# A change to a kernel

A Trainium2 kernel in Tile for eight cores. Each change is traced through the code before it is run; then its result is given, and at the end why.

## The inputs

From the reference program:

~~~python
D_MODEL = 2048
BATCH = 1
SEQ = 1024
DEPTH = 1
D_MIX = D_MODEL
D_HGRN = D_MIX // 2
D_GLA = D_MIX - D_HGRN
HGRN_DK = 128
HGRN_HEADS = D_HGRN // HGRN_DK
HGRN_DV = D_HGRN // HGRN_HEADS
GLA_HEADS = 4
GLA_DK_TOTAL = D_GLA // 2
GLA_DK = GLA_DK_TOTAL // GLA_HEADS
GLA_DV = D_GLA // GLA_HEADS
GLA_GATE_RANK = 16
GLA_GATE_TAU = 16.0
PLE_DIM = 256
CHUNK = 64
EPS = 1e-6
IN_SPLITS = [D_HGRN, D_HGRN, D_HGRN, D_HGRN,
             GLA_DK_TOTAL, GLA_DK_TOTAL, D_GLA, D_GLA,
             GLA_GATE_RANK]
D_IN = sum(IN_SPLITS)
kernel_name = "hgrn2_gla_parallel_heads_ple"
_drawn_inputs = setup_float32
def setup_float32(seed: int = 0) -> dict:
    key = jax.random.key(0)
    ks = jax.random.split(key, 16)
    f32 = jnp.float32
    nrm = lambda k, shape, s: (jax.random.normal(k, shape, f32) * s)
    gain = lambda k, shape: 1.0 + 0.02 * jax.random.normal(k, shape, f32)
    return {
        "x": jax.random.normal(ks[0], (BATCH, SEQ, D_MODEL), f32),
        "p": jax.random.normal(ks[1], (DEPTH, BATCH, SEQ, PLE_DIM), f32),
        "norm_mix_w": gain(ks[2], (DEPTH, D_MODEL)),
        "w_in": nrm(ks[3], (DEPTH, D_MODEL, D_IN), D_MODEL ** -0.5),
        "hgrn_lb": nrm(ks[4], (DEPTH + 1, D_HGRN), 0.1),
        "gla_gate_w2": nrm(ks[5], (DEPTH, GLA_GATE_RANK, GLA_DK_TOTAL), GLA_GATE_RANK ** -0.5),
        "gla_gate_b": nrm(ks[6], (DEPTH, GLA_DK_TOTAL), 0.01),
        "hgrn_norm_w": gain(ks[7], (DEPTH, D_HGRN)),
        "gla_norm_w": gain(ks[8], (DEPTH, D_GLA)),
        "w_out": nrm(ks[9], (DEPTH, D_MIX, D_MODEL), D_MIX ** -0.5),
        "ple_proj": nrm(ks[10], (DEPTH, PLE_DIM, D_MODEL), PLE_DIM ** -0.5),
        "ple_norm_w": gain(ks[11], (DEPTH, D_MODEL)),
        "ple_gate_norm_w": gain(ks[12], (DEPTH, D_MODEL)),
        "ple_gate_w": nrm(ks[13], (DEPTH, D_MODEL, D_MODEL), D_MODEL ** -0.5),
        "ple_gate_b": nrm(ks[14], (DEPTH, D_MODEL), 0.01),
        "final_norm_w": gain(ks[15], (D_MODEL,)),
    }
def setup_float32(seed=0):
    import zlib
    import numpy as np
    out = dict(_drawn_inputs(seed))
    spreads = {}
    factors = {'norm_mix_w': 3.28,
     'hgrn_lb': 8.0,
     'gla_gate_b': 30.002,
     'hgrn_norm_w': 86.989,
     'gla_norm_w': 91.462,
     'ple_norm_w': 200.0,
     'ple_gate_norm_w': 64.0,
     'ple_gate_b': 200.0,
     'final_norm_w': 20.712}
    for name, (base, spread) in spreads.items():
        noise = np.random.default_rng([zlib.crc32(name.encode()), seed]).standard_normal(out[name].shape)
        drawn = base * np.exp(spread * noise) if base else spread * noise
        out[name] = __import__('jax').numpy.asarray(drawn.astype(out[name].dtype))
    for name, factor in factors.items():
        out[name] = (out[name] * factor).astype(out[name].dtype)
    return out
def setup_inputs():
    return {k: jnp.asarray(v).astype(jnp.bfloat16) for k, v in setup_float32(0).items()}
~~~

## The kernel

This version passes the check below.

~~~python
from contextlib import ExitStack
import numpy as np
from concourse import bass, mybir
from concourse.libnrt import PhysicalAddress, get_dma_mask_from_physical, logical_to_physical_core_id
from concourse.kernels.custom_comms.operand import DstId, remote_transfer
BF = mybir.dt.bfloat16
F32 = mybir.dt.float32
U16 = mybir.dt.uint16
ACT = mybir.ActivationFunctionType
OP = mybir.AluOpType
AX = mybir.AxisListType
POOL = mybir.EngineType.Pool
SP = mybir.EngineType.SP
DVE = mybir.EngineType.DVE
PEE = mybir.EngineType.PE
RG = [list(range(8))]
D = 2048
KT = 16
EPS = 1e-6
SCALE = 128.0 ** -0.5
LEVELS = (2, 4, 8, 16, 32, 64)
T = 512
def input_shard_spec():
    return {}
def core_of(arm, r):
    pd = logical_to_physical_core_id(arm.logical - arm.logical % 8 + r, arm.node_id_4, trn_type="TRN2")
    return PhysicalAddress.from_phys(pd), get_dma_mask_from_physical(int(arm) % 128, pd)
def level_masks():
    j = np.arange(128)[:, None]
    i = np.arange(128)[None, :]
    ms = [((j // 2 == i // 2) & (j <= i))]
    for m in (2, 4, 8):
        ms.append((j // (2 * m) == i // (2 * m)) & (j % (2 * m) < m) & (i % (2 * m) >= m))
    return np.stack([m.astype(np.float32) for m in ms], 1)
def halves(t, m):
    v = t.rearrange("p (n two m) -> p n two m", two=2, m=m)
    return v[:, :, 0, :], v[:, :, 1, :]
def kernel(tc, ins, outs):
    nc = tc.nc
    V, S, G, PE = nc.vector, nc.scalar, nc.gpsimd, nc.tensor
    x, out, w_in = ins["x"][0], outs[0][0], ins["w_in"][0]
    pid = nc.partition_id()
    half = pid // 4
    hg = pid % 4
    with (
        tc.sbuf_pool(name="big", bufs=1) as big,
        tc.sbuf_pool(name="one", bufs=1) as one,
        tc.sbuf_pool(name="two", bufs=2) as two,
        tc.psum_pool(name="pacc", bufs=3) as pacc,
        tc.psum_pool(name="ptp", bufs=2) as ptp,
        tc.psum_pool(name="psc", bufs=3) as psc,
        ExitStack() as order,
    ):
        def acc(shape=(128, 512), dt=F32):
            return pacc.tile(list(shape), dt, name="acc", tag="acc")
        def tps(shape, dt=BF):
            return ptp.tile(list(shape), dt, name="tp", tag="tp")
        def scb(shape=(128, 4, 128), dt=F32):
            return psc.tile(list(shape), dt, name="sc", tag="sc")
        WH, WG, GAT = 0, 32768, 32768 + 25088
        wf, wq, wi, wz = [big.tile([128, KT, 256], BF, name=f"wh{i}", offset=WH + 8192 * i) for i in range(4)]
        gv = big.tile([128, KT, 272], BF, name="gv", offset=WG)
        gkw = big.tile([128, KT, 128], BF, name="gkw", offset=WG + 8704)
        gqw = big.tile([128, KT, 128], BF, name="gqw", offset=WG + 12800)
        gz = big.tile([128, KT, 256], BF, name="gz", offset=WG + 16896)
        xt = [big.tile([128, D], BF, name=f"xt{i}", offset=GAT + 4096 * i) for i in range(4)]
        xs = [big.tile([128, D], BF, name=f"xs{i}", offset=GAT + 16384 + 4096 * i) for i in range(2)]
        idf = big.tile([128, 128], F32, name="idf", offset=GAT + 24576)
        mkf = big.tile([128, 512], F32, name="mkf", offset=GAT + 25088)
        po = big.tile([128, 4, 256], BF, name="po", offset=GAT + 27136)
        scr = big.tile([128, 1024], BF, name="scr", offset=GAT + 29184)
        UT = GAT + 32768
        uT = big.tile([128, KT, T], BF, name="uT", offset=UT)
        def wload(dst, col, n):
            nc.sync.dma_start(out=dst, in_=w_in[:, bass.ds(col, n)].rearrange("(k p) c -> p k c", p=128))
        def xload(i):
            nc.sync.dma_start(out=xt[i][:], in_=x[bass.ds(half * 512 + i * 128, 128), :])
        ident_d = nc.inline_tensor(np.eye(128, dtype=np.float32), name="ident_f32")
        masks_d = nc.inline_tensor(level_masks().reshape(128, 512), name="masks_f32")
        warm = one.tile([1, 8], F32, name="warm")
        V.memset(warm[:], 0.0)
        S.activation(out=warm[:], in_=warm[:], func=ACT.Silu)
        xload(0)
        nc.scalar.dma_start(out=idf[:], in_=ident_d[:, :])
        rows = one.tile([16, 2, 128], BF, name="rows")
        w2 = one.tile([16, 128], BF, name="w2")
        def row(i, n, ap):
            nc.sync.dma_start(out=rows[i:i + n, 1, :], in_=ap.rearrange("(a p) -> a p", p=128))
        nc.scalar.dma_start(out=rows[:, 0, :], in_=ins["norm_mix_w"][0].rearrange("(a p) -> a p", p=128))
        wload(gv[:, :, 0:256], hg * 256 + 5120, 256)
        nc.sync.dma_start(out=gv[:, :, 256:272], in_=w_in[:, 7168:7184].rearrange("(k p) c -> p k c", p=128))
        xload(1)
        xload(2)
        xload(3)
        wload(wf[:], hg * 256 + 1024, 256)
        for a in range(2):
            row(4 + 2 * a, 2, ins["hgrn_lb"][a, bass.ds(hg * 256, 256)])
        row(8, 2, ins["hgrn_norm_w"][0, bass.ds(hg * 256, 256)])
        row(10, 2, ins["gla_norm_w"][0, bass.ds(hg * 256, 256)])
        row(12, 1, ins["gla_gate_b"][0, bass.ds(hg * 128, 128)])
        row(0, 4, ins["ple_gate_norm_w"][0, bass.ds(hg * 512, 512)])
        nc.sync.dma_start(out=w2[:], in_=ins["gla_gate_w2"][0, :, bass.ds(hg * 128, 128)])
        wload(wq[:], hg * 256, 256)
        wload(gkw[:], hg * 128 + 4608, 128)
        wload(gqw[:], hg * 128 + 4096, 128)
        nc.sync.dma_start(out=mkf[:], in_=masks_d[:, :])
        wload(wi[:], hg * 256 + 2048, 256)
        wload(wz[:], hg * 256 + 3072, 256)
        wload(gz[:], hg * 256 + 6144, 256)
        nc.sync.dma_start(out=po[:], in_=ins["p"][0, 0, bass.ds(half * 512, 512), :].rearrange("(b p) c -> p b c", p=128))
        plw = one.tile([128, 2, 512], BF, name="plw")
        nc.sync.dma_start(out=plw[:], in_=ins["ple_proj"][0, :, bass.ds(hg * 512, 512)].rearrange("(k p) c -> p k c", p=128))
        pnw = one.tile([128, 512], BF, name="pnw")
        nc.sync.dma_start(out=pnw[:], in_=ins["ple_norm_w"][0:1, bass.ds(hg * 512, 512)].to_broadcast((128, 512)))
        mhalf = one.tile([128, 4], F32, name="mhalf")
        G.memset(mhalf[:], -0.5)
        def rsqrt_into(dst, src):
            G.tensor_tensor(out=dst, in0=src, in1=mhalf[:, 0:src.shape[1]], op=OP.pow)
        ident = one.tile([128, 128], BF, name="ident")
        V.tensor_copy(out=ident[:], in_=idf[:])
        prf = one.tile([128, 32], F32, name="prf")
        def params(i, n):
            prp = tps((128, 16))
            PE.transpose(prp[:, 0:n], rows[0:n, i, :], ident[0:n, 0:n])
            V.tensor_copy(out=prf[:, 16 * i:16 * i + n], in_=prp[:, 0:n])
        params(0, 16)
        nmw, pgw, gb1 = prf[:, 0:16], prf[:, 16:20], prf[:, 28:29]
        vH = one.tile([128, 4, 256], BF, name="vH")
        vG = one.tile([128, 4, 256], BF, name="vG")
        sz = one.tile([128, 4, 512], BF, name="sz")
        st = one.tile([128, 4, 4], F32, name="st")
        def token_proj(i, w, c, n):
            ps = acc((128, n))
            for k in range(KT):
                PE.matmul(ps[:], lhsT=uT[:, k, i * 128:(i + 1) * 128], rhs=w[:, k, c:c + n], start=(k == 0), stop=(k == KT - 1))
            return ps
        def make_u(i):
            s_ = st[:, i, :]
            S.activation(out=scr[:], in_=xt[i][:, 0:1024], func=ACT.Square, accum_out=s_[:, 0:1])
            if i == 0:
                V.scalar_tensor_tensor(out=xs[1][:, 0:1024], in0=xt[i][:, 1024:2048], scalar=1.0, in1=xt[i][:, 1024:2048], op0=OP.mult, op1=OP.mult, accum_out=s_[:, 1:2])
            else:
                S.activation(out=scr[:], in_=xt[i][:, 1024:2048], func=ACT.Square, accum_out=s_[:, 1:2])
            V.tensor_add(out=s_[:, 2:3], in0=s_[:, 0:1], in1=s_[:, 1:2])
            V.tensor_scalar(out=s_[:, 2:3], in0=s_[:, 2:3], scalar1=1.0 / D, scalar2=EPS, op0=OP.mult, op1=OP.add)
            rsqrt_into(s_[:, 3:4], s_[:, 2:3])
            V.tensor_scalar(out=xs[i % 2][:], in0=xt[i][:], scalar1=s_[:, 3:4], scalar2=None, op0=OP.mult)
            for q2 in range(2):
                tp = scb((128, 8, 128), BF)
                for a in range(8):
                    k = q2 * 8 + a
                    PE.transpose(tp[:, a, :], xs[i % 2][:, k * 128:(k + 1) * 128], ident[:])
                V.tensor_tensor(out=uT[:, q2 * 8:q2 * 8 + 8, i * 128:(i + 1) * 128], in0=tp[:], in1=nmw[:, q2 * 8:q2 * 8 + 8, None].to_broadcast((128, 8, 128)), op=OP.mult)
        with tc.manual_schedule(engines={DVE, POOL}):
            for i in range(4):
                make_u(i)
        glr = one.tile([128, 4, 16], BF, name="glr")
        for i in range(4):
            ps = token_proj(i, gv, 0, 272)
            S.copy(out=vG[:, i, :], in_=ps[:, 0:256])
            S.copy(out=glr[:, i, :], in_=ps[:, 256:272])
        params(1, 13)
        dl = one.tile([128, 2], F32, name="dl")
        V.tensor_sub(out=dl[:], in0=prf[:, 20:22], in1=prf[:, 22:24])
        lb = one.tile([128, 2], F32, name="lb")
        S.activation(out=lb[:], in_=dl[:], func=ACT.Tanh, scale=0.5)
        V.tensor_scalar(out=lb[:], in0=lb[:], scalar1=0.5, scalar2=0.5, op0=OP.mult, op1=OP.add)
        c0 = one.tile([128, 2], F32, name="c0")
        V.tensor_scalar(out=c0[:], in0=lb[:], scalar1=0.5, scalar2=0.5, op0=OP.mult, op1=OP.add)
        c1 = one.tile([128, 2], F32, name="c1")
        V.tensor_scalar(out=c1[:], in0=lb[:], scalar1=-0.5, scalar2=0.5, op0=OP.mult, op1=OP.add)
        c1n = one.tile([128, 2], F32, name="c1n")
        V.tensor_scalar(out=c1n[:], in0=lb[:], scalar1=0.5, scalar2=-0.5, op0=OP.mult, op1=OP.add)
        nws = one.tile([128, 4], F32, name="nws")
        V.tensor_scalar(out=nws[:, 0:2], in0=prf[:, 26:28], scalar1=SCALE, scalar2=None, op0=OP.mult)
        V.tensor_scalar(out=nws[:, 2:4], in0=prf[:, 24:26], scalar1=SCALE, scalar2=None, op0=OP.mult)
        mk = one.tile([128, 4, 128], U16, name="mk")
        G.tensor_copy(out=mk[:].rearrange("p a b -> p (a b)"), in_=mkf[:])
        Kz = [[one.tile([128, T], BF, name=f"kz{i}{j}") for j in range(2)] for i in range(2)]
        for a in Kz:
            for b in a:
                G.memset(b[:], 0.0)
        Ab = [one.tile([128, 4, 128], BF, name=f"Ab{i}") for i in range(3)]
        for a in Ab:
            G.memset(a[:], 0.0)
        Qi = [one.tile([128, T], BF, name=f"Qi{i}") for i in range(3)]
        Sl = big.tile([128, 4, 512], F32, name="Sl", offset=WH + 16384)
        Sb = one.tile([128, 3, 512], BF, name="Sb")
        Sf = [one.tile([128, 256], BF, name=f"Sf{i}") for i in range(2)]
        Sin = [one.tile([128, 256], BF, name=f"Sin{i}") for i in range(2)]
        for s_ in Sin:
            G.memset(s_[:], 0.0)
        Pc = one.tile([128, 3, 4], F32, name="Pc")
        OFF = (256, 384, 0)
        DV = (128, 128, 256)
        def t16(name, bufs=2):
            return two.tile([128, T], BF, name=name, tag=name, bufs=bufs)
        def t32(name, bufs=2):
            return two.tile([128, T], F32, name=name, tag=name, bufs=bufs)
        def feat_proj(w, c):
            ps = acc()
            for k in range(KT):
                PE.matmul(ps[:], lhsT=w[:, k, c:c + 128], rhs=uT[:, k, :], start=(k == 0), stop=(k == KT - 1))
            return ps
        def ladder(hd, q, k, F, E, kz):
            kev, kod = Kz[kz]
            R = t32("R", 3)
            r = {}
            f0, f1 = halves(F[:], 1)
            r0, r1 = halves(R[:], 1)
            q0, q1 = halves(q[:], 1)
            k0, k1 = halves(k[:], 1)
            Q1 = t16("Q1")
            a0, a1 = halves(Q1[:], 1)
            G.memset(r1, 1.0)
            G.tensor_copy(out=halves(kev[:], 1)[0], in_=k0)
            G.tensor_copy(out=halves(kod[:], 1)[1], in_=k1)
            S.copy(out=a0, in_=q0)
            S.copy(out=r0, in_=f1)
            E.tensor_tensor(op=OP.mult, out=a1, in0=q1, in1=f1)
            E.tensor_tensor(op=OP.mult, out=f1, in0=f1, in1=f0)
            for m in LEVELS:
                X = t16(f"X{m}")
                x0, x1 = halves(X[:], m)
                f0, f1 = halves(F[:], m)
                r0, r1 = halves(R[:], m)
                q0, q1 = halves(q[:], m)
                k0, k1 = halves(k[:], m)
                n = T // (2 * m)
                E.tensor_tensor(op=OP.mult, out=x0, in0=k0, in1=r0)
                E.tensor_tensor(op=OP.mult, out=x1, in0=q1, in1=f1)
                E.tensor_tensor(op=OP.mult, out=r0, in0=r0, in1=f1[:, :, m - 1:m].to_broadcast((128, n, m)))
                E.tensor_tensor(op=OP.mult, out=f1, in0=f1, in1=f0[:, :, m - 1:m].to_broadcast((128, n, m)))
                r[m] = X
            Ks = t16("Ks")
            E.tensor_tensor(op=OP.mult, out=Ks[:], in0=k[:], in1=R[:])
            E.tensor_tensor(op=OP.mult, out=Qi[hd][:], in0=q[:], in1=F[:])
            E.tensor_copy(out=Pc[:, hd, 0:3], in_=F[:].rearrange("p (c t) -> p c t", t=128)[:, 0:3, 127])
            r.update(kev=kev, kod=kod, Q1=Q1, q=q, Ks=Ks, F=F)
            return r
        def state_gen(hd, r):
            dv = DV[hd]
            v = (vH[:, :, 0:128], vH[:, :, 128:256], vG[:])[hd]
            o = OFF[hd]
            kp = tps((128, 4, 128))
            for c in range(4):
                PE.transpose(kp[:, c, :], r["Ks"][:, c * 128:(c + 1) * 128], ident[:])
            kT = two.tile([128, 4, 128], BF, name="kT", tag="kT")
            S.copy(out=kT[:], in_=kp[:])
            yield
            yield
            for c2 in range(0, 4, 512 // dv):
                sp = scb((128, 512 // dv, dv))
                for c in range(c2, c2 + 512 // dv):
                    PE.matmul(sp[:, c - c2, :], lhsT=kT[:, c, :], rhs=v[:, c, :], start=True, stop=True)
                for c in range(c2, c2 + 512 // dv):
                    if c == 0:
                        V.tensor_copy(out=Sl[:, 0, o:o + dv], in_=sp[:, 0, :])
                    else:
                        V.scalar_tensor_tensor(out=Sl[:, c, o:o + dv], in0=Sl[:, c - 1, o:o + dv], scalar=r["F"][:, c * 128 + 127:c * 128 + 128], in1=sp[:, c - c2, :], op0=OP.mult, op1=OP.add)
                yield
            S.copy(out=Sf[0][:, o - 256:o - 256 + dv] if hd < 2 else Sf[1][:], in_=Sl[:, 3, o:o + dv])
            for c in (1, 2):
                V.tensor_mul(out=Pc[:, hd, c:c + 1], in0=Pc[:, hd, c:c + 1], in1=Pc[:, hd, c - 1:c])
        def carry(hd):
            o, dv = OFF[hd], DV[hd]
            si = Sin[1][:] if hd == 2 else Sin[0][:, o - 256:o - 256 + dv]
            for c in range(3):
                V.scalar_tensor_tensor(out=Sb[:, c, o:o + dv], in0=si, scalar=Pc[:, hd, c:c + 1], in1=Sl[:, c, o:o + dv], op0=OP.mult, op1=OP.add)
        def score_gen(hd, r):
            A = Ab[hd]
            ch = [slice(c * 128, (c + 1) * 128) for c in range(4)]
            for i, m in enumerate((1, 2, 4, 8)):
                ps = scb()
                for c in range(4):
                    if m == 1:
                        PE.matmul(ps[:, c, :], lhsT=r["kev"][:, ch[c]], rhs=r["Q1"][:, ch[c]], start=True, stop=False)
                        PE.matmul(ps[:, c, :], lhsT=r["kod"][:, ch[c]], rhs=r["q"][:, ch[c]], start=False, stop=True)
                    else:
                        PE.matmul(ps[:, c, :], lhsT=r[m][:, ch[c]], rhs=r[m][:, ch[c]], start=True, stop=True)
                V.copy_predicated(out=A[:], mask=mk[:, i:i + 1, :].to_broadcast((128, 4, 128)), data=ps[:])
                yield
            for m in (16, 32, 64):
                ps = scb()
                for c in range(4):
                    PE.matmul(ps[:, c, :], lhsT=r[m][:, ch[c]], rhs=r[m][:, ch[c]], start=True, stop=True)
                for b in range(0, 128, 2 * m):
                    S.copy(out=A[b:b + m, :, b + m:b + 2 * m], in_=ps[b:b + m, :, b + m:b + 2 * m])
                yield
        def feat_gen(w, c, done):
            ps = acc()
            for k in range(KT):
                PE.matmul(ps[:], lhsT=w[:, k, c:c + 128], rhs=uT[:, k, :], start=(k == 0), stop=(k == KT - 1))
                yield
            done(ps)
        def token_gen(i, w, n, done):
            ps = acc((128, n))
            for k in range(KT):
                PE.matmul(ps[:], lhsT=uT[:, k, i * 128:(i + 1) * 128], rhs=w[:, k, 0:n], start=(k == 0), stop=(k == KT - 1))
                yield
            done(ps)
        def weave(main, side=(), every=4):
            side = iter(side)
            for n, _ in enumerate(main):
                if n % every == every - 1:
                    next(side, None)
            for _ in side:
                pass
        def part(main, side, every):
            for n, _ in enumerate(main):
                if n % every == every - 1:
                    next(side, None)
        order.enter_context(tc.manual_schedule(engines={PEE}))
        glrT = one.tile([16, T], BF, name="glrT")
        gF = t32("F", 3)
        def gate_gen():
            glrT_p = tps((16, T))
            for i in range(4):
                PE.transpose(glrT_p[:, i * 128:(i + 1) * 128], glr[:, i, :], ident[:])
            S.copy(out=glrT[:], in_=glrT_p[:])
            yield
            yield
            lg = acc()
            PE.matmul(lg[:], lhsT=w2[:], rhs=glrT[:], start=True, stop=True)
            ab, mx, mn = [big.tile([128, T], F32, name=f"gt{i}", offset=GAT + 2048 * i) for i in range(3)]
            gb1n = one.tile([128, 1], F32, name="gb1n")
            V.tensor_scalar(out=gb1n[:], in0=gb1, scalar1=-1.0, scalar2=None, op0=OP.mult)
            S.activation(out=ab[:], in_=lg[:], func=ACT.Abs, bias=gb1)
            S.activation(out=mx[:], in_=lg[:], func=ACT.Relu, scale=-1.0, bias=gb1n[:])
            S.activation(out=ab[:], in_=ab[:], func=ACT.Exp, scale=-1.0)
            S.activation(out=ab[:], in_=ab[:], func=ACT.Ln, bias=1.0)
            G.tensor_tensor(out=mn[:], in0=mx[:], in1=ab[:], op=OP.add)
            S.activation(out=gF[:], in_=mn[:], func=ACT.Exp, scale=-1.0 / 16.0)
            yield
        pT = one.tile([128, 2, 512], BF, name="pT")
        def pt_gen():
            pT_p = scb((128, 2, 512), BF)
            for a in range(2):
                for b in range(4):
                    PE.transpose(pT_p[:, a, b * 128:(b + 1) * 128], po[:, b, a * 128:(a + 1) * 128], ident[:])
                yield
            S.copy(out=pT[:], in_=pT_p[:])
        Fh = [t32("F", 3) for _ in range(2)]
        kk = [t16("k", 3) for _ in range(3)]
        qq = [t16("q", 3) for _ in range(3)]
        def put_f(hd):
            def done(ps):
                th = t32("R", 3)
                S.activation(out=th[:], in_=ps[:], func=ACT.Tanh, scale=0.5)
                S.activation(out=Fh[hd][:], in_=th[:], func=ACT.Identity, scale=c1[:, hd:hd + 1], bias=c0[:, hd:hd + 1])
                S.activation(out=kk[hd][:], in_=th[:], func=ACT.Identity, scale=c1n[:, hd:hd + 1], bias=c1[:, hd:hd + 1])
            return done
        def put(dst, func=ACT.Copy):
            return lambda ps: S.activation(out=dst, in_=ps[:], func=func)
        weave(feat_gen(wf, 0, put_f(0)), gate_gen(), 4)
        weave(feat_gen(wq, 0, put(qq[0][:], ACT.Silu)))
        lad = {0: ladder(0, qq[0], kk[0], Fh[0], V, 0)}
        weave(feat_gen(gkw, 0, put(kk[2][:])))
        weave(feat_gen(gqw, 0, put(qq[2][:])))
        lad[2] = ladder(2, qq[2], kk[2], gF, G, 1)
        weave(feat_gen(wf, 128, put_f(1)), pt_gen(), 8)
        sg = score_gen(0, lad[0])
        part(feat_gen(wq, 128, put(qq[1][:], ACT.Silu)), sg, 4)
        for i in range(4):
            part(token_gen(i, wi, 256, put(vH[:, i, :])), sg, 4)
        lad[1] = ladder(1, qq[1], kk[1], Fh[1], V, 0)
        Yb = [one.tile([128, 4, 512], BF, name=f"Yb{b}") for b in range(4)]
        Hb = [one.tile([128, 4, 516], U16, name=f"Hb{b}") for b in range(4)]
        Fs = [one.tile([128, 4, 2], U16, name=f"Fs{b}") for b in range(4)]
        gat = [big.tile([128, 8, 512], BF, name=f"gat{b}", offset=GAT + 8192 * b) for b in range(4)]
        with tc.collective(replica_groups=RG, shared_outs=[t[:] for t in (*Sin, *Yb, *Hb, *Fs, *gat)], sems=18) as cc:
            def send_state(i):
                for arm in tc.SwitchCoreId([POOL], n=512):
                    me = arm.logical % 8
                    if me < 4:
                        pa, m = core_of(arm, me + 4)
                        cc.remote_dma(Sin[i][:], Sf[i][:], remote_sem=cc.sems[i], pid=pa.pnc, routing_id=pa.rid, dma_engine_mask=m)
                    else:
                        cc.wait_entry_barrier(synchronizes=[])
                        cc.wait_inc(cc.sems[i], 8, acquire=[Sin[i][:]])
            def share(sem, src, dst):
                for arm in tc.SwitchCoreId([POOL], n=512):
                    me = arm.logical % 8
                    tr = []
                    for d in range(4):
                        pa, m = core_of(arm, me - me % 4 + d)
                        assert m == 0xFFFF
                        tr.append(remote_transfer(dst_ids=[DstId(rid=pa.rid, pnc=pa.pnc)], dma_engine_mask=0xF << (4 * d),
                                                  remote_sem=cc.sems[sem].sem, src=src[:], dst=dst[:, me % 4, :]))
                    cc.remote_dma_fused(tr)
                cc.wait_inc(cc.sems[sem], 16, acquire=[dst[:]])
            wo = big.tile([128, KT, 512], BF, name="wo", offset=WH)
            nc.sync.dma_start(out=wo[:], in_=ins["w_out"][0, :, bass.ds(hg * 512, 512)].rearrange("(k p) c -> p k c", p=128))
            wg_at, wz_at, ut_at = [WG], [WG + 16896], [UT]
            def late(at, shape, dt, name):
                n = int(np.prod(shape[1:])) * (4 if dt == F32 else 2)
                t = big.tile(list(shape), dt, name=name, offset=at[0])
                at[0] += (n + 31) // 32 * 32
                return t
            rot = {}
            def spin(name, dt=BF, n=512, at=None, bufs=2):
                if name not in rot:
                    rot[name] = [0, [late(at or wg_at, (128, n), dt, f"{name}{i}") for i in range(bufs)]]
                r_ = rot[name]
                r_[0] += 1
                return r_[1][r_[0] % len(r_[1])]
            xq = late(wg_at, (128, 4, 512), BF, "xq")
            nc.sync.dma_start(out=xq[:], in_=x[bass.ds(half * 512, 512), bass.ds(hg * 512, 512)].rearrange("(b p) c -> p b c", p=128))
            er = late(wg_at, (128, 4, 512), BF, "er")
            def z_gen(i, w, o):
                return token_gen(i, w, 256, put(sz[:, i, o:o + 256], ACT.Silu))
            weave(z_gen(0, wz, 256), state_gen(0, lad[0]), 4)
            weave(z_gen(0, gz, 0))
            weave(z_gen(1, wz, 256), state_gen(1, lad[1]), 5)
            send_state(0)
            weave(z_gen(1, gz, 0), state_gen(2, lad[2]), 4)
            send_state(1)
            sg = score_gen(1, lad[1])
            part(z_gen(2, wz, 256), sg, 3)
            for _ in sg:
                pass
            for hd in range(2):
                carry(hd)
            weave(score_gen(2, lad[2]))
            carry(2)
            def readout(b):
                o = scb((128, 512))
                bs = slice(b * 128, (b + 1) * 128)
                for n, hd in enumerate((2, 0, 1)):
                    os_ = slice(OFF[hd], OFF[hd] + DV[hd])
                    v = (vH[:, b, 0:128], vH[:, b, 128:256], vG[:, b, :])[hd]
                    if b == 0:
                        s_prev = Sin[1][:] if hd == 2 else Sin[0][:, OFF[hd] - 256:OFF[hd] - 256 + DV[hd]]
                    else:
                        s_prev = Sb[:, b - 1, os_]
                    PE.matmul(o[:, os_], lhsT=Ab[hd][:, b, :], rhs=v, start=(n == 0), stop=False, skip_group_check=True)
                    PE.matmul(o[:, os_], lhsT=Qi[hd][:, bs], rhs=s_prev, start=False, stop=True, skip_group_check=True)
                ss = two.tile([128, 4], F32, name="ss", tag="ss")
                sq = spin("sq")
                for hd in range(3):
                    os_ = slice(OFF[hd], OFF[hd] + DV[hd])
                    S.activation(out=sq[:, os_], in_=o[:, os_], func=ACT.Square, scale=SCALE / DV[hd] ** 0.5, accum_out=ss[:, hd:hd + 1])
                V.tensor_scalar(out=ss[:, 0:3], in0=ss[:, 0:3], scalar1=EPS, scalar2=None, op0=OP.add)
                rs = two.tile([128, 4], F32, name="rs", tag="rs")
                rsqrt_into(rs[:, 0:3], ss[:, 0:3])
                y = spin("y", bufs=4)
                for hd in range(3):
                    os_ = slice(OFF[hd], OFF[hd] + DV[hd])
                    V.scalar_tensor_tensor(out=y[:, os_], in0=o[:, os_], scalar=rs[:, hd:hd + 1], in1=sz[:, b, os_], op0=OP.mult, op1=OP.mult)
                return y
            def send_y(b, y):
                tp = tps((128, 4, 128))
                for j in range(4):
                    PE.transpose(tp[:, j, :], y[:, j * 128:(j + 1) * 128], ident[:])
                ym = spin("ym")
                V.tensor_tensor(out=ym[:].rearrange("p (j t) -> p j t", j=4), in0=tp[:], in1=nws[:, :, None].to_broadcast((128, 4, 128)), op=OP.mult)
                share(2 + b, ym, Yb[b])
            ys = [readout(0)]
            weave(z_gen(2, gz, 0))
            ys.append(readout(1))
            weave(z_gen(3, wz, 256))
            ys.append(readout(2))
            weave(z_gen(3, gz, 0))
            gw = big.tile([128, KT, 512], BF, name="gw", offset=WH + 16384)
            nc.sync.dma_start(out=gw[:], in_=ins["ple_gate_w"][0, :, bass.ds(hg * 512, 512)].rearrange("(k p) c -> p k c", p=128))
            gbb = late(ut_at, (128, 512), BF, "gbb")
            nc.sync.dma_start(out=gbb[:], in_=ins["ple_gate_b"][0:1, bass.ds(hg * 512, 512)].to_broadcast((128, 512)))
            fnw = late(ut_at, (128, 512), BF, "fnw")
            nc.sync.dma_start(out=fnw[:], in_=ins["final_norm_w"][bass.ds(hg * 512, 512)].rearrange("(a d) -> a d", a=1).to_broadcast((128, 512)))
            Hm = [late(ut_at, (128, 516), U16, f"Hm{b}") for b in range(4)]
            def e_batch(b):
                ps = acc()
                for a in range(2):
                    PE.matmul(ps[:], lhsT=pT[:, a, b * 128:(b + 1) * 128], rhs=plw[:, a, :], start=(a == 0), stop=(a == 1))
                sq = spin("sq")
                S.activation(out=sq[:], in_=ps[:], func=ACT.Square, accum_out=Hm[b][:, 514:516].bitcast(F32))
                V.tensor_mul(out=er[:, b, :], in0=ps[:], in1=pnw[:])
            send_y(0, ys[0])
            e_batch(0)
            ys.append(readout(3))
            e_batch(1)
            send_y(1, ys[1])
            e_batch(2)
            send_y(2, ys[2])
            e_batch(3)
            send_y(3, ys[3])
            hf = [late(ut_at, (128, 512), F32, f"hf{b}") for b in range(4)]
            def w_out(b):
                ps = acc()
                for s in range(4):
                    for j in range(4):
                        k = 8 + 2 * s + j if j < 2 else 2 * s + j - 2
                        PE.matmul(ps[:], lhsT=Yb[b][:, s, j * 128:(j + 1) * 128], rhs=wo[:, k, :], start=(s + j == 0), stop=(s + j == 6))
                V.tensor_add(out=hf[b][:], in0=ps[:], in1=xq[:, b, :])
            def share_h(b):
                hb = spin("hb", at=ut_at, bufs=1)
                V.tensor_copy(out=hb[:], in_=hf[b][:])
                sq = spin("sq")
                S.activation(out=sq[:], in_=hf[b][:], func=ACT.Square, accum_out=Hm[b][:, 512:514].bitcast(F32))
                tp = tps((128, 4, 128))
                for j in range(4):
                    PE.transpose(tp[:, j, :], hb[:, j * 128:(j + 1) * 128], ident[:])
                V.tensor_tensor(out=Hm[b][:, 0:512].bitcast(BF).rearrange("p (j t) -> p j t", j=4), in0=tp[:], in1=pgw[:, :, None].to_broadcast((128, 4, 128)), op=OP.mult)
                share(6 + b, Hm[b], Hb[b])
            def gate(b):
                sm = two.tile([128, 4], F32, name="sm", tag="sm")
                sums = Hb[b][:].rearrange("p s f -> p (s f)").bitcast(F32).rearrange("p (s f) -> p f s", s=4)[:, 256:258, :]
                V.reduce_sum(out=sm[:, 0:2], in_=sums, axis=AX.X)
                V.tensor_scalar(out=sm[:, 0:2], in0=sm[:, 0:2], scalar1=1.0 / D, scalar2=EPS, op0=OP.mult, op1=OP.add)
                rsqrt_into(sm[:, 2:4], sm[:, 0:2])
                e2 = spin("e2", at=wz_at)
                V.tensor_scalar(out=e2[:], in0=er[:, b, :], scalar1=sm[:, 3:4], scalar2=0.5, op0=OP.mult, op1=OP.mult)
                ps = acc()
                for s in range(4):
                    for j in range(4):
                        PE.matmul(ps[:], lhsT=Hb[b][:, s, j * 128:(j + 1) * 128].bitcast(BF), rhs=gw[:, 4 * s + j, :], start=(s + j == 0), stop=(s + j == 6))
                return sm, e2, ps
            def gate_out(b, sm, e2, ps):
                lgt = spin("lgt", F32, at=wz_at)
                V.scalar_tensor_tensor(out=lgt[:], in0=ps[:], scalar=sm[:, 2:3], in1=gbb[:], op0=OP.mult, op1=OP.add)
                S.activation(out=lgt[:], in_=lgt[:], func=ACT.Tanh, scale=0.5)
                V.scalar_tensor_tensor(out=lgt[:], in0=lgt[:], scalar=1.0, in1=e2[:], op0=OP.add, op1=OP.mult)
                V.tensor_add(out=hf[b][:], in0=hf[b][:], in1=lgt[:])
                fm = two.tile([128, 2], U16, name="fm", tag="fm")
                sq = spin("sq")
                S.activation(out=sq[:], in_=hf[b][:], func=ACT.Square, accum_out=fm[:].bitcast(F32))
                share(10 + b, fm, Fs[b])
            def finish(b):
                fs = two.tile([128, 2], F32, name="fs", tag="fs")
                V.reduce_sum(out=fs[:, 0:1], in_=Fs[b][:].rearrange("p s f -> p (s f)").bitcast(F32), axis=AX.X)
                V.tensor_scalar(out=fs[:, 0:1], in0=fs[:, 0:1], scalar1=1.0 / D, scalar2=EPS, op0=OP.mult, op1=OP.add)
                rsqrt_into(fs[:, 1:2], fs[:, 0:1])
                om = spin("om", at=wz_at)
                V.scalar_tensor_tensor(out=om[:], in0=hf[b][:], scalar=fs[:, 1:2], in1=fnw[:], op0=OP.mult, op1=OP.mult)
                for arm in tc.SwitchCoreId([POOL, SP], n=512):
                    me = arm.logical % 8
                    pa, m = core_of(arm, 0)
                    cc.remote_dma(gat[b][:, me, :], om[:], remote_sem=cc.sems[14 + b], pid=pa.pnc, routing_id=pa.rid, dma_engine_mask=m)
                    if me == 0:
                        cc.wait_inc(cc.sems[14 + b], 4 * 16 + 4 * 8, acquire=[gat[b][:]])
                        for q in range(2):
                            nc.sync.dma_start(out=out[512 * q + 128 * b:512 * q + 128 * b + 128, :].rearrange("p (r f) -> p r f", f=512), in_=gat[b][:, 4 * q:4 * q + 4, :])
            w_out(0)
            w_out(1)
            share_h(0)
            w_out(2)
            share_h(1)
            w_out(3)
            share_h(2)
            g = gate(0)
            share_h(3)
            for b in range(4):
                gate_out(b, *g)
                if b < 3:
                    g = gate(b + 1)
                finish(b)
~~~

## The check

Each version is built for the chip and then run in the instruction-level simulator with its race detector on. The run must end, and the outputs must be finite and agree with the reference within bounds. A version can fail by a data race, a semaphore race, a deadlock, NaN or inf, wrong values, a read of memory that it has not written, or a refusal by the build. The simulator fills memory that was never written with NaN and refuses most reads of bytes that still belong to an earlier tile. Tile gives a tile its slot at its first write; tiles of one tag take their slots in the order in which the code first writes them, while other ready work may be reordered; a deadlock over slots is found when the kernel is built. The race detector takes semaphore waits and drains, with what follows from them, as order. Queue order serves between TensorE's matmuls and transposes, except in the row-tile case below; on another engine it does not order a compute instruction's write after an earlier compute instruction's read, whatever the distance. It also counts as data races, when nothing orders them, two engines on one PSUM bank and 32-partition quadrant, reads included; two matmuls from different row tiles of one tiling mode into one bank and quadrant; and two Pool instructions in which different Q7 cores both read or both write the same 16 partitions, the cores being counted from each operand's start partition. A wait on an engine's compute instruction covers its earlier compute instructions. Most reads of SBUF or PSUM bytes last written under another tensor's name are refused, padding included.

## Change 1, to the kernel above

~~~diff
--- before.py
+++ after.py
@@ -57,7 +57,7 @@
             return ptp.tile(list(shape), dt, name="tp", tag="tp")
         def scb(shape=(128, 4, 128), dt=F32):
             return psc.tile(list(shape), dt, name="sc", tag="sc")
-        WH, WG, GAT = 0, 32768, 32768 + 25088
+        WH, WG, GAT = 0, 32768, 32768 + 25152
         wf, wq, wi, wz = [big.tile([128, KT, 256], BF, name=f"wh{i}", offset=WH + 8192 * i) for i in range(4)]
         gv = big.tile([128, KT, 272], BF, name="gv", offset=WG)
         gkw = big.tile([128, KT, 128], BF, name="gkw", offset=WG + 8704)
@@ -69,7 +69,7 @@
         mkf = big.tile([128, 512], F32, name="mkf", offset=GAT + 25088)
         po = big.tile([128, 4, 256], BF, name="po", offset=GAT + 27136)
         scr = big.tile([128, 1024], BF, name="scr", offset=GAT + 29184)
-        UT = GAT + 32768
+        UT = GAT + 33024
         uT = big.tile([128, KT, T], BF, name="uT", offset=UT)
         def wload(dst, col, n):
             nc.sync.dma_start(out=dst, in_=w_in[:, bass.ds(col, n)].rearrange("(k p) c -> p k c", p=128))
@@ -112,6 +112,7 @@
         nc.sync.dma_start(out=plw[:], in_=ins["ple_proj"][0, :, bass.ds(hg * 512, 512)].rearrange("(k p) c -> p k c", p=128))
         pnw = one.tile([128, 512], BF, name="pnw")
         nc.sync.dma_start(out=pnw[:], in_=ins["ple_norm_w"][0:1, bass.ds(hg * 512, 512)].to_broadcast((128, 512)))
+        G.tensor_scalar(out=pnw[:], in0=pnw[:], scalar1=0.5, scalar2=None, op0=OP.mult)
         mhalf = one.tile([128, 4], F32, name="mhalf")
         G.memset(mhalf[:], -0.5)
         def rsqrt_into(dst, src):
@@ -184,7 +185,7 @@
         for a in Ab:
             G.memset(a[:], 0.0)
         Qi = [one.tile([128, T], BF, name=f"Qi{i}") for i in range(3)]
-        Sl = big.tile([128, 4, 512], F32, name="Sl", offset=WH + 16384)
+        Sl = big.tile([128, 4, 512], F32, name="Sl", offset=WG)
         Sb = one.tile([128, 3, 512], BF, name="Sb")
         Sf = [one.tile([128, 256], BF, name=f"Sf{i}") for i in range(2)]
         Sin = [one.tile([128, 256], BF, name=f"Sin{i}") for i in range(2)]
@@ -212,9 +213,14 @@
             k0, k1 = halves(k[:], 1)
             Q1 = t16("Q1")
             a0, a1 = halves(Q1[:], 1)
-            G.memset(r1, 1.0)
-            G.tensor_copy(out=halves(kev[:], 1)[0], in_=k0)
-            G.tensor_copy(out=halves(kod[:], 1)[1], in_=k1)
+            if hd == 1:
+                V.memset(r1, 1.0)
+                S.copy(out=halves(kev[:], 1)[0], in_=k0)
+                S.copy(out=halves(kod[:], 1)[1], in_=k1)
+            else:
+                G.memset(r1, 1.0)
+                G.tensor_copy(out=halves(kev[:], 1)[0], in_=k0)
+                G.tensor_copy(out=halves(kod[:], 1)[1], in_=k1)
             S.copy(out=a0, in_=q0)
             S.copy(out=r0, in_=f1)
             E.tensor_tensor(op=OP.mult, out=a1, in0=q1, in1=f1)
@@ -322,7 +328,7 @@
             yield
             lg = acc()
             PE.matmul(lg[:], lhsT=w2[:], rhs=glrT[:], start=True, stop=True)
-            ab, mx, mn = [big.tile([128, T], F32, name=f"gt{i}", offset=GAT + 2048 * i) for i in range(3)]
+            ab, mx, mn = [big.tile([128, T], F32, name=f"gt{i}", offset=GAT + 16384 + 2048 * i) for i in range(3)]
             gb1n = one.tile([128, 1], F32, name="gb1n")
             V.tensor_scalar(out=gb1n[:], in0=gb1, scalar1=-1.0, scalar2=None, op0=OP.mult)
             S.activation(out=ab[:], in_=lg[:], func=ACT.Abs, bias=gb1)
@@ -366,9 +372,8 @@
         lad[1] = ladder(1, qq[1], kk[1], Fh[1], V, 0)
         Yb = [one.tile([128, 4, 512], BF, name=f"Yb{b}") for b in range(4)]
         Hb = [one.tile([128, 4, 516], U16, name=f"Hb{b}") for b in range(4)]
-        Fs = [one.tile([128, 4, 2], U16, name=f"Fs{b}") for b in range(4)]
-        gat = [big.tile([128, 8, 512], BF, name=f"gat{b}", offset=GAT + 8192 * b) for b in range(4)]
-        with tc.collective(replica_groups=RG, shared_outs=[t[:] for t in (*Sin, *Yb, *Hb, *Fs, *gat)], sems=18) as cc:
+        gat = [big.tile([128, 8, 516], U16, name=f"gat{b}", offset=GAT + 8256 * b) for b in range(4)]
+        with tc.collective(replica_groups=RG, shared_outs=[t[:] for t in (*Sin, *Yb, *Hb, *gat)], sems=14) as cc:
             def send_state(i):
                 for arm in tc.SwitchCoreId([POOL], n=512):
                     me = arm.logical % 8
@@ -391,7 +396,7 @@
                 cc.wait_inc(cc.sems[sem], 16, acquire=[dst[:]])
             wo = big.tile([128, KT, 512], BF, name="wo", offset=WH)
             nc.sync.dma_start(out=wo[:], in_=ins["w_out"][0, :, bass.ds(hg * 512, 512)].rearrange("(k p) c -> p k c", p=128))
-            wg_at, wz_at, ut_at = [WG], [WG + 16896], [UT]
+            sl_at, wg_at, wz_at, ut_at = [WG], [WG + 8192], [WG + 16896], [UT]
             def late(at, shape, dt, name):
                 n = int(np.prod(shape[1:])) * (4 if dt == F32 else 2)
                 t = big.tile(list(shape), dt, name=name, offset=at[0])
@@ -406,23 +411,29 @@
                 return r_[1][r_[0] % len(r_[1])]
             xq = late(wg_at, (128, 4, 512), BF, "xq")
             nc.sync.dma_start(out=xq[:], in_=x[bass.ds(half * 512, 512), bass.ds(hg * 512, 512)].rearrange("(b p) c -> p b c", p=128))
-            er = late(wg_at, (128, 4, 512), BF, "er")
             def z_gen(i, w, o):
                 return token_gen(i, w, 256, put(sz[:, i, o:o + 256], ACT.Silu))
             weave(z_gen(0, wz, 256), state_gen(0, lad[0]), 4)
-            weave(z_gen(0, gz, 0))
-            weave(z_gen(1, wz, 256), state_gen(1, lad[1]), 5)
+            weave(z_gen(1, wz, 256))
+            weave(z_gen(2, wz, 256), state_gen(2, lad[2]), 4)
+            send_state(1)
+            weave(z_gen(3, wz, 256))
+            gw = big.tile([128, KT, 512], BF, name="gw", offset=WH + 16384)
+            nc.sync.dma_start(out=gw[:], in_=ins["ple_gate_w"][0, :, bass.ds(hg * 512, 512)].rearrange("(k p) c -> p k c", p=128))
+            weave(z_gen(0, gz, 0), state_gen(1, lad[1]), 4)
             send_state(0)
-            weave(z_gen(1, gz, 0), state_gen(2, lad[2]), 4)
-            send_state(1)
             sg = score_gen(1, lad[1])
-            part(z_gen(2, wz, 256), sg, 3)
-            for _ in sg:
+            part(z_gen(1, gz, 0), sg, 3)
+            sg2 = score_gen(2, lad[2])
+            zg = z_gen(2, gz, 0)
+            for g_ in (sg, sg2):
+                for _ in g_:
+                    for _ in range(3):
+                        next(zg, None)
+            for _ in zg:
                 pass
-            for hd in range(2):
+            for hd in (2, 0, 1):
                 carry(hd)
-            weave(score_gen(2, lad[2]))
-            carry(2)
             def readout(b):
                 o = scb((128, 512))
                 bs = slice(b * 128, (b + 1) * 128)
@@ -443,7 +454,7 @@
                 V.tensor_scalar(out=ss[:, 0:3], in0=ss[:, 0:3], scalar1=EPS, scalar2=None, op0=OP.add)
                 rs = two.tile([128, 4], F32, name="rs", tag="rs")
                 rsqrt_into(rs[:, 0:3], ss[:, 0:3])
-                y = spin("y", bufs=4)
+                y = spin("y", bufs=4, at=sl_at)
                 for hd in range(3):
                     os_ = slice(OFF[hd], OFF[hd] + DV[hd])
                     V.scalar_tensor_tensor(out=y[:, os_], in0=o[:, os_], scalar=rs[:, hd:hd + 1], in1=sz[:, b, os_], op0=OP.mult, op1=OP.mult)
@@ -454,15 +465,13 @@
                     PE.transpose(tp[:, j, :], y[:, j * 128:(j + 1) * 128], ident[:])
                 ym = spin("ym")
                 V.tensor_tensor(out=ym[:].rearrange("p (j t) -> p j t", j=4), in0=tp[:], in1=nws[:, :, None].to_broadcast((128, 4, 128)), op=OP.mult)
-                share(2 + b, ym, Yb[b])
-            ys = [readout(0)]
-            weave(z_gen(2, gz, 0))
-            ys.append(readout(1))
-            weave(z_gen(3, wz, 256))
-            ys.append(readout(2))
+                yms[b] = ym
+            def share_y(b):
+                share(2 + b, yms[b], Yb[b])
+            yms = {}
+            er = late(sl_at, (128, 4, 512), BF, "er")
+            ys = [readout(0), readout(1)]
             weave(z_gen(3, gz, 0))
-            gw = big.tile([128, KT, 512], BF, name="gw", offset=WH + 16384)
-            nc.sync.dma_start(out=gw[:], in_=ins["ple_gate_w"][0, :, bass.ds(hg * 512, 512)].rearrange("(k p) c -> p k c", p=128))
             gbb = late(ut_at, (128, 512), BF, "gbb")
             nc.sync.dma_start(out=gbb[:], in_=ins["ple_gate_b"][0:1, bass.ds(hg * 512, 512)].to_broadcast((128, 512)))
             fnw = late(ut_at, (128, 512), BF, "fnw")
@@ -474,16 +483,21 @@
                     PE.matmul(ps[:], lhsT=pT[:, a, b * 128:(b + 1) * 128], rhs=plw[:, a, :], start=(a == 0), stop=(a == 1))
                 sq = spin("sq")
                 S.activation(out=sq[:], in_=ps[:], func=ACT.Square, accum_out=Hm[b][:, 514:516].bitcast(F32))
-                V.tensor_mul(out=er[:, b, :], in0=ps[:], in1=pnw[:])
+                S.copy(out=er[:, b, :], in_=ps[:])
+            ys.append(readout(2))
             send_y(0, ys[0])
             e_batch(0)
             ys.append(readout(3))
+            share_y(0)
+            send_y(1, ys[1])
+            share_y(1)
             e_batch(1)
-            send_y(1, ys[1])
             e_batch(2)
             send_y(2, ys[2])
+            share_y(2)
             e_batch(3)
             send_y(3, ys[3])
+            share_y(3)
             hf = [late(ut_at, (128, 512), F32, f"hf{b}") for b in range(4)]
             def w_out(b):
                 ps = acc()
@@ -509,7 +523,7 @@
                 V.tensor_scalar(out=sm[:, 0:2], in0=sm[:, 0:2], scalar1=1.0 / D, scalar2=EPS, op0=OP.mult, op1=OP.add)
                 rsqrt_into(sm[:, 2:4], sm[:, 0:2])
                 e2 = spin("e2", at=wz_at)
-                V.tensor_scalar(out=e2[:], in0=er[:, b, :], scalar1=sm[:, 3:4], scalar2=0.5, op0=OP.mult, op1=OP.mult)
+                V.scalar_tensor_tensor(out=e2[:], in0=er[:, b, :], scalar=sm[:, 3:4], in1=pnw[:], op0=OP.mult, op1=OP.mult)
                 ps = acc()
                 for s in range(4):
                     for j in range(4):
@@ -521,25 +535,26 @@
                 S.activation(out=lgt[:], in_=lgt[:], func=ACT.Tanh, scale=0.5)
                 V.scalar_tensor_tensor(out=lgt[:], in0=lgt[:], scalar=1.0, in1=e2[:], op0=OP.add, op1=OP.mult)
                 V.tensor_add(out=hf[b][:], in0=hf[b][:], in1=lgt[:])
-                fm = two.tile([128, 2], U16, name="fm", tag="fm")
                 sq = spin("sq")
-                S.activation(out=sq[:], in_=hf[b][:], func=ACT.Square, accum_out=fm[:].bitcast(F32))
-                share(10 + b, fm, Fs[b])
-            def finish(b):
-                fs = two.tile([128, 2], F32, name="fs", tag="fs")
-                V.reduce_sum(out=fs[:, 0:1], in_=Fs[b][:].rearrange("p s f -> p (s f)").bitcast(F32), axis=AX.X)
-                V.tensor_scalar(out=fs[:, 0:1], in0=fs[:, 0:1], scalar1=1.0 / D, scalar2=EPS, op0=OP.mult, op1=OP.add)
-                rsqrt_into(fs[:, 1:2], fs[:, 0:1])
-                om = spin("om", at=wz_at)
-                V.scalar_tensor_tensor(out=om[:], in0=hf[b][:], scalar=fs[:, 1:2], in1=fnw[:], op0=OP.mult, op1=OP.mult)
-                for arm in tc.SwitchCoreId([POOL, SP], n=512):
+                om = spin("om", U16, 516, at=wz_at)
+                S.activation(out=sq[:], in_=hf[b][:], func=ACT.Square, accum_out=om[:, 512:514].bitcast(F32))
+                V.tensor_mul(out=om[:, 0:512].bitcast(BF), in0=hf[b][:], in1=fnw[:])
+                for arm in tc.SwitchCoreId([POOL], n=512):
                     me = arm.logical % 8
                     pa, m = core_of(arm, 0)
-                    cc.remote_dma(gat[b][:, me, :], om[:], remote_sem=cc.sems[14 + b], pid=pa.pnc, routing_id=pa.rid, dma_engine_mask=m)
-                    if me == 0:
-                        cc.wait_inc(cc.sems[14 + b], 4 * 16 + 4 * 8, acquire=[gat[b][:]])
+                    cc.remote_dma(gat[b][:, me, 0:514], om[:, 0:514], remote_sem=cc.sems[10 + b], pid=pa.pnc, routing_id=pa.rid, dma_engine_mask=m)
+            def finish(b):
+                for arm in tc.SwitchCoreId([POOL, SP, DVE], n=512):
+                    if arm.logical % 8 == 0:
+                        cc.wait_inc(cc.sems[10 + b], 4 * 16 + 4 * 8, acquire=[gat[b][:]])
+                        fs = two.tile([128, 4], F32, name="fs", tag="fs")
+                        V.reduce_sum(out=fs[:, 0:2], in_=gat[b][:].rearrange("p r f -> p (r f)").bitcast(F32).rearrange("p (q s f) -> p q f s", q=2, s=4)[:, :, 256, :], axis=AX.X)
+                        V.tensor_scalar(out=fs[:, 0:2], in0=fs[:, 0:2], scalar1=1.0 / D, scalar2=EPS, op0=OP.mult, op1=OP.add)
+                        rsqrt_into(fs[:, 2:4], fs[:, 0:2])
                         for q in range(2):
-                            nc.sync.dma_start(out=out[512 * q + 128 * b:512 * q + 128 * b + 128, :].rearrange("p (r f) -> p r f", f=512), in_=gat[b][:, 4 * q:4 * q + 4, :])
+                            g4 = gat[b][:, 4 * q:4 * q + 4, 0:512].bitcast(BF)
+                            V.tensor_scalar(out=g4, in0=g4, scalar1=fs[:, 2 + q:3 + q], scalar2=None, op0=OP.mult)
+                            nc.sync.dma_start(out=out[512 * q + 128 * b:512 * q + 128 * b + 128, :].rearrange("p (r f) -> p r f", f=512), in_=g4)
             w_out(0)
             w_out(1)
             share_h(0)
@@ -553,4 +568,6 @@
                 gate_out(b, *g)
                 if b < 3:
                     g = gate(b + 1)
-                finish(b)
+                if b > 0:
+                    finish(b - 1)
+            finish(3)
~~~

### Trace

1. Hunks, in order.
   - GAT moves 64 bytes and UT moves 256 more.
   - `pnw` is halved once on Pool.
   - `Sl` moves from WH+16384 to WG.
   - Ladder 1 uses VectorE/ScalarE for the `r1` fill and the `kev`/`kod` copies.
   - The gate scratch tiles move to GAT+16384.
   - `Fs` goes; `gat` becomes [128,8,516] U16; sems go from 18 to 14.
   - Late regions are split with `sl_at`, and `er` moves there.
   - States run 0, 2, 1, with `gw` loaded earlier. Scores are woven with `z_gen(2, gz, 0)`, and carries run 2, 0, 1.
   - `send_y` is split from `share_y`. `er` is written by ScalarE without `pnw`, and `e2` takes `pnw`.
   - `gate_out` sends unnormalised rows plus a sum. `finish` on core 0 normalises in place and stores. The tail is staggered.

2. Do the offsets in `big` still tile? GAT = 57920. The four `gat` tiles take 4 × 8256 = 33024 bytes and end exactly at UT = 90944; `uT` ends at 107328. At `wz_at` = WG+16896, in order of first spin: `e2` 2 × 1024, `lgt` 2 × 2048, `om` 2 × 1056 (1032 rounded up), together 8256, ending at WG+25152 = GAT. In `sl_at`, `er` takes 4096 and `y` 4 × 1024, ending at WG+8192. In `wg_at`, `xq` 4096, `sq` 2048 and `ym` 2048 end at WG+16384, below 16896. `ut_at`: 1024 + 1024 + 4 × 1056 + 4 × 2048 + 1024 = 15488 of 16384. Nothing spills.

3. Total space in bytes, since it is near the limit.
   - `big`: 107328.
   - `one`, parameters and early tiles up to `mk`: 13888. `Kz`, `Ab`, `Qi`, `Sb`: 13312. `Sf`, `Sin`, `Pc`, `glrT`, `gb1n`, `pT`: 5216. `Yb` and `Hb`: 16384 + 16512. That gives 65312.
   - `two`: 22 bf16 tiles are 22528, 6 fp32 tiles 12288, `kT` 2048, small tags 256; 37120.
   - The sum is 209760. The Trainium skill's SBUF page gives about 208 KiB usable, 212992, so about 3.2 KB remain. The old sum was 209632, a growth of 128.

4. Does any overlay hit live data? `Sl` at WG..WG+8192 covers `gv`, whose last reader is the `token_proj` loop. `xq` covers the tail of `gv` and most of `gkw`, both finished before the collective. `y` and `er` cover `Sl`. The last reads of `Sl` are in `carry`, and `for hd in (2, 0, 1): carry(hd)` stands before `readout(0)` and every `e_batch`, so Tile has an earlier read to order each write after. `gw` covers `wi` and `wz`; its DMA now follows `weave(z_gen(3, wz, 256))`, the last `wz` read. `e2`, `lgt` and `om` cover `gz`, last read in `weave(z_gen(3, gz, 0))`. `gbb` covers `uT` after that same line. The gate scratch covers `xs`, last read by the transposes of `make_u`.

5. Could the new order of states deadlock over slots? `Ks` has two buffers, so ladder 1's `Ks` waits for lad[0]'s, read by the transposes of `state_gen(0)`. On the ordered PE queue those are still the first state transposes, and nothing ahead of them needs ladder 1's result. `state_gen(2)` needs lad[2] only. `state_gen(1)` comes third and takes the kT slot of state 0, released by its matmuls. `R` has three buffers: th0, R0, R2, then th1 in th0's slot and R1 in R0's, free after ladder 0. The X tiles of ladder 1 wait for `score_gen(0)`, whose seven groups are issued within the 80 steps of `part` at every 4 before ladder 1. No cycle appears.

6. Ladder 1's new writers: `S.copy` into `kev` even columns and `kod` odd columns overwrites lad[0]'s data, which `score_gen(0)` read at m=1. Tile orders that write after the read. The other columns keep their zeros. Both engines may write bf16 SBUF at stride 2. These close.

7. The woven scores: `part(z_gen(1, gz, 0), sg, 3)` makes 16 steps and 5 draws from `sg`. Two yields remain, giving 6 steps of `zg`; `sg2` has 7 yields for the next 10, and `for _ in zg` drains the rest. Both score generators end before the carries. `zg` holds one `acc` bank of three and `scb` tiles rotate through their V or S readers.

8. Sends of state: `send_state(1)` follows `state_gen(2)`, which writes `Sf[1]`; `send_state(0)` follows states 0 and 1, which fill both halves of `Sf[0]`. The weave drains its side, so both copies are traced first. The receiver waits for 8 on separate sems, so swapping the order cannot mix increments.

9. Shares of y: `yms[b] = ym` precedes each `share_y(b)`. `ym` has two buffers; `send_y(2)` reuses the first after `share_y(0)` was issued, and its write waits on that transfer. Sems 2–5, 6–9 and 10–13 fit into 14.

10. Values of the PLE path: before, er·rs·0.5 with er = ps·pnw; now e2 = er·rs·(pnw/2). Halving bf16 is exact. `pnw` is written by its DMA before the Pool op, and the square sum still comes from `ps`. ScalarE may read PSUM and both readers of `ps` are on it. The algebra matches.

11. Final norm: `om[:, 512:514].bitcast(F32)` sits at byte 1024, aligned, and gets the sum of squares; 0:512 gets hf·fnw. The remote copy sends 0:514, so 514:516 of `gat` is never written. Is it read? Viewed as fp32 a row is 258 wide; index 256 is U16 512:514, and `g4` takes 0:512. The padding is touched by no instruction; `acquire=[gat[b][:]]` names it, and that is an ordering list. The view "p (q s f) -> p q f s" at f=256 gives [128,2,4], reduced to [128,2]. Row q=0 sums cores 0–3, and q=1 sums 4–7, matching `half = pid // 4`.

12. Finish: `rsqrt_into(fs[:, 2:4], fs[:, 0:2])` gives `mhalf[:, 0:2]`, legal shapes on SBUF. `V.tensor_scalar` scales `g4` in place with scalar fs[:, 2+q], then the SP DMA reads it. The arm lists POOL, SP and DVE, exactly the engines used. The wait of 64+32 = 96 keeps the count of eight sends, each b on its own sem. The extra bf16 rounding is small.

13. Can the staggered tail block? For b=1, core 0 enters `finish(0)` after its own sends 0 and 1 and after all its `share_h`. Other cores need nothing later from core 0 for send 0, so 96 is reached. `om` for b=2 reuses slot 0 after the local send finishes; that send does not depend on `finish`. `fs` is allocated inside one arm; how the builder treats that is not printed.

14. Weighing: no certain fault was found. The riskiest new access is VectorE's in-place read and write of `gat` after remote writes, closed by `cc.wait_inc(cc.sems[10 + b], 4 * 16 + 4 * 8, acquire=[gat[b][:]])` at the full count. Remaining doubt lies in the arm with DVE and its local tile, and in the padding named by the acquire. The forecast is a pass.

Verdict before the run: it passes the check (chance of passing: 77 in 100).

### Result

The version passed the check.

## Why change 1 passed

A near version deadlocked:

~~~text
concourse.bass_interp.DeadlockException: Deadlock detected!
Tile om1_7071 (needed by I-7072, InstActivation from kernel.py::540) is waiting for a slot of tag 'offset=56864 bytes=1056 bufs=1 align_bytes=32' of pool 'big' (bufs=1); live tiles on the bytes of that tag's free slots: gat0_828.
If tiles on the same bytes must be live at the same time, give one of them other bytes, for example with offset= or a larger ring window.
Core 0, ins I-7074, BassTileSwitchBlock from kernel.py::542 deadlocked waiting for instruction I-7072, InstActivation from kernel.py::540 to complete in instruction I-7074
[cut]
~~~

From that version to this one:

~~~diff
--- before.py
+++ after.py
@@ -58,5 +58,5 @@
         def scb(shape=(128, 4, 128), dt=F32):
             return psc.tile(list(shape), dt, name="sc", tag="sc")
-        WH, WG, GAT = 0, 32768, 32768 + 25088
+        WH, WG, GAT = 0, 32768, 32768 + 25152
         wf, wq, wi, wz = [big.tile([128, KT, 256], BF, name=f"wh{i}", offset=WH + 8192 * i) for i in range(4)]
         gv = big.tile([128, KT, 272], BF, name="gv", offset=WG)
~~~

The boundary in question is the byte after the second `om` tile. `wz_at` starts at WG+16896 = 49664. Two `e2` tiles (2048 bytes) and two `lgt` tiles (4096) bring it to 55808. `spin("om", U16, 516, at=wz_at)` makes rows of 1032 bytes, which `late` rounds to 1056, so `om0` is at 55808 and `om1` runs from 56864 to 57920. Before the change `om` was 512 bf16, 1024 bytes each, and ended at 57856, the old GAT.

`32768 + 25152` puts GAT at 57920, where `om1` ends. The near version kept `32768 + 25088`, so `gat0` began at 57856 and shared 64 bytes with `om1`. Its message names exactly that: `offset=56864 bytes=1056`, live tile `gat0_828`.

The cycle follows. `spin` counts before it indexes, so the first `om`, for b=0, is the `om1` of the message. The activation I-7072 writes it, and the send's I-7074 waits for I-7072. `gat0` stays live until `finish(0)` has read it, and `finish(0)` needs that send.

The deciding rule comes from the message: tiles live at the same time need different bytes. Tile found this while building, so nothing reached a chip.

The trace in hindsight. The forecast was right. Step 2 decided it: it summed the `wz_at` tiles to 8256 with 1032 rounded to 1056 and found the end "at WG+25152 = GAT", the boundary that the near version missed by 64 bytes.

Step 13 is false in "`om` for b=2 reuses slot 0": `spin` picks `r_[0] % 2` after the increment, so b=0 and b=2 both use `om1`. In step 7 `for _ in zg` has nothing left to drain: the 21 `next` calls under `sg2` cover the last 10 steps and the end of `zg`.

The pass settles for the check the two doubts of step 14: the `fs` tile made inside an arm with DVE, and the padding 514:516 of `gat` that `acquire=[gat[b][:]]` names. The first was a guess at builder behaviour left out of the printed code.

To carry over. When a change widens a tile placed by a running offset, add up that region with each tile's rounding and compare its end with the next fixed offset, above all where the neighbour stays live until work that needs the widened tile.
